# A change to a kernel

A Trainium2 kernel in raw Bass for eight cores. Each change is traced through the code before it is run; then its result is given, and at the end why.

## The inputs

From the reference program:

~~~python
D_MODEL = 1024
BATCH = 8
SEQ = 2048
DEPTH = 2
DEC_BATCH = 128
DEC_SEQ = 1
PAST_LEN = 16384
PAGE_SIZE = 128
N_EVEN = (DEPTH + 1) // 2
N_ODD = DEPTH // 2
D_POOL = D_MODEL // 2
POOL_WINDOWS = (2, 4, 8, 16)
N_POOL_GROUPS = len(POOL_WINDOWS)
POOL_GROUP = D_POOL // N_POOL_GROUPS
POOL_HIST = max(POOL_WINDOWS) - 1
D_CONV = D_MODEL // 2
CONV_WIDTH = 3
CONV_HIST = CONV_WIDTH - 1
D_IN_EVEN = D_POOL + 3 * D_CONV
D_MIX_EVEN = D_POOL + D_CONV
D_GATE = D_MODEL
CHUNK = 128
N_SG_HEADS = 8
SG_HEAD = D_GATE // N_SG_HEADS
D_FF = -(-8 * D_MODEL // (3 * 256)) * 256
EPS = 1e-6
kernel_name = "hybrid_pool_shortconv_chunkgmlp_decode_step"
def setup_inputs(seed: int = 0) -> dict:
    key = jax.random.key(seed)
    ks = jax.random.split(key, 24)
    nrm = lambda k, shape, s: jax.random.normal(k, shape, jnp.float32) * s
    return {
        "x_prompt": nrm(ks[0], (BATCH, SEQ, D_MODEL), 1.0),
        "x_sample": nrm(ks[1], (DEC_BATCH, DEC_SEQ, D_MODEL), 1.0),
        "state_pool": nrm(ks[2], (N_EVEN, DEC_BATCH, POOL_HIST, D_POOL), 1.0),
        "state_conv": nrm(ks[3], (N_EVEN, DEC_BATCH, CONV_HIST, D_CONV), 1.0),
        "norm_mix": 1.0 + nrm(ks[4], (DEPTH, D_MODEL), 0.05),
        "norm_ffn": 1.0 + nrm(ks[5], (DEPTH, D_MODEL), 0.05),
        "norm_final": 1.0 + nrm(ks[6], (D_MODEL,), 0.05),
        "w_in_even": nrm(ks[7], (N_EVEN, D_MODEL, D_IN_EVEN), D_MODEL ** -0.5),
        "w_pool": nrm(ks[8], (N_EVEN, N_POOL_GROUPS, POOL_GROUP, POOL_GROUP), POOL_GROUP ** -0.5),
        "pool_scale": 1.0 + nrm(ks[9], (N_EVEN, D_POOL), 0.1),
        "conv_w": nrm(ks[10], (N_EVEN, CONV_WIDTH, D_CONV), CONV_WIDTH ** -0.5),
        "w_out_even": nrm(ks[11], (N_EVEN, D_MIX_EVEN, D_MODEL), D_MIX_EVEN ** -0.5),
        "w_in_odd": nrm(ks[12], (N_ODD, D_MODEL, 2 * D_GATE), D_MODEL ** -0.5),
        "norm_sg": 1.0 + nrm(ks[13], (N_ODD, D_GATE), 0.05),
        "w_s": nrm(ks[14], (N_ODD, N_SG_HEADS, CHUNK, CHUNK), CHUNK ** -0.5),
        "b_s": 1.0 + nrm(ks[15], (N_ODD, N_SG_HEADS, CHUNK), 0.1),
        "w_out_odd": nrm(ks[16], (N_ODD, D_GATE, D_MODEL), D_GATE ** -0.5),
        "ffn_w_gate": nrm(ks[17], (DEPTH, D_MODEL, D_FF), D_MODEL ** -0.5),
        "ffn_w_up": nrm(ks[18], (DEPTH, D_MODEL, D_FF), D_MODEL ** -0.5),
        "ffn_w_down": nrm(ks[19], (DEPTH, D_FF, D_MODEL), D_FF ** -0.5),
    }
~~~

## The kernel

This version passes the check below. Parts that the changes do not touch are left out, as marked.

~~~python
import contextlib
import numpy as np
import concourse.bass as bass
import concourse.mybir as mybir
from concourse.bass_utils import run_bass_kernel_spmd
F32 = mybir.dt.float32
BF16 = mybir.dt.bfloat16
ALU = mybir.AluOpType
AF = mybir.ActivationFunctionType
AX = mybir.AxisListType
NCORES = 8
D = 1024
KC = 8
SEQ = 2048
NS = 16
T = SEQ + NS
DFF = 2816
NJ = DFF // 128
EPS = 1e-6
WINS = (2, 4, 8, 16)
W = 344
NT = 6
PL = W - NS
TU = ((0, 512), (512, 512), (1024, 512), (1536, 256), (1792, 272))
NB = 17
WSLOT = 4096
NWSLOT = 3
GROUPS = ((8, 8, 6), (6, 8, 8))
def prompt_width(n):
    return PL if n == NT - 1 else W
def ffn_groups(l):
    gs, j = [], 0
    for n in GROUPS[l]:
        gs.append(list(range(j, j + n)))
        j += n
    return gs
def dn_parts(chunks):
    half = (len(chunks) + 1) // 2
    return [chunks[:half], chunks[half:]]
def seven_down_group(l, g):
    return g + 1 < len(GROUPS[l]) and GROUPS[l][g] == 8
# ... lines 42 to 49 left out
    def ffn(l):
        for g, chunks in enumerate(ffn_groups(l)):
            for jj in range(chunks[0] // 2, chunks[-1] // 2 + 1):
                plan.append((f"gu{l}_{jj}", 2 * KC * 256))
            for i, part in enumerate(dn_parts(chunks)):
                plan.append((f"dn{l}_{g}_{i}", len(part) * 1024))
# ... lines 56 to 69 left out
def _kmajor(w):
    C = w.shape[1]
    return w.reshape(KC, 128, C).transpose(1, 0, 2)
# ... lines 73 to 75 left out
    def put(name, arr):
        o, n = offs[name]
        a = np.ascontiguousarray(arr).reshape(128, -1)
        assert a.shape[1] == n, (name, a.shape, n)
        out[:, o:o + n] = a
# ... lines 81 to 93 left out
        for jj in range(NJ // 2):
# ... lines 95 to 109 left out
VC_NMIX = 0
VC_NFFN = 16
VC_NFIN = 32
VC_PSCALE = 40
VC_CONVW = 44
NVEC = 56
def pack_vecs(inp):
    v = np.empty((128, NVEC), np.float32)
    def cols(a):
        return a.reshape(-1, 128).T
    v[:, VC_NMIX:VC_NMIX + 16] = cols(inp["norm_mix"].reshape(-1))
    v[:, VC_NFFN:VC_NFFN + 16] = cols(inp["norm_ffn"].reshape(-1))
    v[:, VC_NFIN:VC_NFIN + 8] = cols(inp["norm_final"])
    v[:, VC_PSCALE:VC_PSCALE + 4] = cols(inp["pool_scale"][0])
    v[:, VC_CONVW:VC_CONVW + 12] = cols(inp["conv_w"][0].reshape(-1))
    return v
class Mark:
    counted = False
    def __init__(self, sem):
        self.sem = sem
        self.value = {}
        self.n = 0
    def inc(self, *key):
        self.n += 1
        assert self.value.setdefault(key, self.n) == self.n, key
        return self.sem, 1
    def at(self, *key):
        return self.sem, self.value[key] if Mark.counted else 1
class Walk:
    def wait_ge(self, *a, **k):
        return self
    then_inc = matmul = activation = tensor_tensor = scalar_tensor_tensor = wait_ge
    tensor_scalar = tensor_reduce = tensor_copy = memset = affine_select = dma_start = wait_ge
def build_program():
    plan, offs, WTOT = weight_plan()
    nc = bass.Bass("TRN2", target_bir_lowering=False, dynamic_dma_scratch_size=8192)
    def din(name, shape):
        return nc.dram_tensor(name, list(shape), F32, kind="ExternalInput").ap()
    def dout(name, shape):
        return nc.dram_tensor(name, list(shape), F32, kind="ExternalOutput").ap()
# ... lines 150 to 166 left out
    d_sums = [nc.dram_tensor(f"h_sums{l}", [128, 36 * W], BF16, kind="Internal").ap() for l in range(2)]
    with contextlib.ExitStack() as st:
        def sb(name, n, dt, parts=128):
            return st.enter_context(nc.sbuf_tensor(name, [parts, n], dt))[:]
        def sem(name):
            return st.enter_context(nc.semaphore(name))
        x = sb("xTs", KC * T, F32)
        h = sb("hTs", KC * T, BF16)
        mix = sb("mix", 8 * T, BF16)
        R1 = sb("R1", 8704, F32)
        ring = [sb(f"wring{i}", WSLOT, BF16) for i in range(NWSLOT)]
        Z = sb("Z", 3840, F32)
# ... lines 179 to 195 left out
        banks = [st.enter_context(nc.psum_tensor(f"bank{i}", [128, 512], F32))[:] for i in range(8)]
        epsc, nhalf = small[:, 33:34], small[:, 32:33]
        def xs(c, n, off=0, w=W):
            return x[:, (n * KC + c) * W + off:(n * KC + c) * W + off + w]
        def hs(k, c0, w):
            return h[:, k * T + c0:k * T + c0 + w]
        def ms(s, c0, w):
            return mix[:, s * T + c0:s * T + c0 + w]
        def vec(i):
            return vecs[:, i:i + 1]
        P = [R1[:, g * (16 + T):(g + 1) * (16 + T)] for g in range(4)]
# ... lines 207 to 236 left out
        SPECIAL = {"v_1": mix[:, 6 * T:6 * T + WSLOT], "u_0": mix[:, 4 * T:4 * T + WSLOT]}
# ... lines 238 to 242 left out
        def wt(name):
            if name in SPECIAL:
                return SPECIAL[name]
            return ring[slot_of[name]][:, 0:offs[name][1]]
        def landed(name):
            if name in SPECIAL:
                return s_own[name], 16
            return s_ring[slot_of[name]], 16 * load_of[name]
        def block_a(l, jj, q, i, k):
            if q in ("A11", "A12", "S1", "A22"):
                o = i * 2048 + ("A11", "A12", "S1", "A22").index(q) * 512 + k * 128
                return wt(f"gu{l}_{jj}")[:, o:o + 128]
            o = (("S2", "S3", "S4").index(q) * 2 + i) * 512 + k * 128
            return sumA[(jj + 1) % 2][:, o:o + 128]
        def block_b(q, p, k):
            if q in ("B11", "B21"):
                return hs(k + 4 * (q == "B21"), 2 * p * W, W)
            if q in ("T1", "B22"):
                return hs(k + 4 * (q == "B22"), (2 * p + 1) * W, W)
            o = (p * 12 + ("T2", "T3", "T4").index(q) * 4 + k) * W
            return hT[:, o:o + W]
        DOWN = [(a + b, p) for a in (0, 2) for (b, p) in ((0, 0), (0, 1), (1, 0), (1, 1), (0, 2), (1, 2))]
        SUMD = [[sumD[i][:, q * 512:(q + 1) * 512] for q in range(3)] for i in range(2)]
        SUMD.append([Zb[:, 6512:7024], Zb[:, 7024:7536], sumE])
        def block_da(l, g, q, mp, k):
            if q in ("A11", "A12", "S1", "A22"):
                o = k * 1024 + (2 * mp + (q in ("S1", "A22"))) * 128
                return wt(f"dn{l}_{g}_{int(q in ('A12', 'A22'))}")[:, o:o + 128]
            return SUMD[mp % 3][("S2", "S3", "S4").index(q)][:, k * 128:(k + 1) * 128]
        def block_db(q, p, k):
            if q in ("B11", "B21"):
                return ms(k + 4 * (q == "B21"), 2 * p * W, W)
            if q in ("T1", "B22"):
                return ms(k + 4 * (q == "B22"), (2 * p + 1) * W, W)
            return block_b(q, p, k)
        def four_sums(p, i):
            return hT[:, (p * 12 + i * 4) * W:(p * 12 + i * 4 + 4) * W].rearrange("p (k t) -> p k t", k=4)
        SEVEN = {1: ("Y", "A11", "B11"), 2: ("X", "A12", "B21"), 6: ("Y", "S2", "T2"), 5: ("Z", "S1", "T1"),
                 7: ("Y", "S3", "T3"), 4: ("Y", "A22", "T4"), 3: ("Z", "S4", "B22")}
        def runs(l, g):
            chunks = ffn_groups(l)[g]
            return [(jj, p) for jj in range(max(chunks[0] // 2, 1), chunks[-1] // 2 + 1) for p in range(NT // 2)]
        s_x = [sem(f"x{n}_landed") for n in range(NT + 1)]
        s_in = {k: sem(f"{k}_landed") for k in ("vecs", "invc", "hp", "hc", "ws00", "wpool", "wsT", "gv", "bs")}
        s_kept = sem("h_sums_kept")
        s_back = [sem(f"h_sums_back{p}") for p in range(NT // 2)]
        s_store = {k: sem(f"{k}_stored") for k in ("ps", "pp", "conv", "v", "y")}
        mm = Mark(sem("product_done"))
# ... lines 291 to 300 left out
        snap, silus, asum, tsum, added, prodv, prodp = (
            Mark(sem("partial_copied")), Mark(sem("silu_of_sum")), Mark(sem("weight_sums")), Mark(sem("h_sums")),
            Mark(sem("partial_added")), Mark(sem("gate_times_up_by_dve")), Mark(sem("gate_times_up_by_pool")))
        sidep, dsum = Mark(sem("h_scaled_by_pool")), Mark(sem("down_weight_sums"))
        msumv, msump = Mark(sem("mix_sums_by_dve")), Mark(sem("mix_sums_by_pool"))
        marks = (sidep, dsum, msumv, msump, snap, silus, asum, tsum, added, prodv, prodp, mm, sqa, root, pcopy, conva, pooled, statea, silu, gelv, gelu, pres, sqv, scaled, convv, diff,
                 xacc, prod, vnorm, biased, gated, setv, sqp, psum, setp, vpow, fin)
        FREED = {"p": (pcopy, "p"), "bx": (convv, "y"), "bc": (convv, "cc"), "bb": (convv, "bb"), "pm": (pooled, "pm"),
# ... lines 309 to 313 left out
        def bank(*key):
            return banks[bank_of.get(key, 0)]
        def backs(l, g):
            return sum(seven_down_group(a, b) for a in range(2) for b in range(3) if (a, b) <= (l, g))
        UNITS = [(g, k) for k in range(NT) for g in (3, 2, 1, 0)]
# ... lines 319 to 331 left out
        def lag_units(it):
            return [it - 3] if it >= 3 else []
        def last_gated(n):
            return next(i for i, (c0, w) in enumerate(TU) if c0 + w >= (n + 1) * W)
        FULL = [(n, 0, W) for n in range(NT)]
        TILES = {"o0": FULL, "d0": FULL, "o1": FULL, "d1": FULL[:-1] + [(NT - 1, 0, 216), (NT - 1, 216, 128)]}
        LAST = len(TILES["d1"]) - 1
        SUMMED = {"o0": KC, "o1": KC, "d0": 6, "d1": 6}
        SIDE0 = (1, 4)
        def side0_of(t):
            return SIDE0 if t < NT - 1 else ()
        def side_of(t):
            return () if t < 3 else (1, 4) if t < LAST - 1 else (1, 4, 6)
        GCOL = {"s0": VC_NMIX, "o0": VC_NFFN, "d0": VC_NMIX + 8, "o1": VC_NFFN + 8}
        def store_last(E, c):
            n, off, w = TILES["d1"][LAST]
            E.wait_ge(*(scaled.at("n", "d1", LAST) if c == 7 else scaled.at("y", LAST, max(
                k for k in range(c + 1) if k not in side_of(LAST)))))
            E.wait_ge(*fin.at(LAST, max(k for k in side_of(LAST) if k <= c)))
            a = (n * KC + c - 1) * W
            def cut(ap):
                return ap[:, a:a + 2 * W].rearrange("p (c t) -> p c t", c=2)[:, :, off:off + w]
            E.dma_start(out=cut(o_y), in_=cut(x)).then_inc(s_store["y"], 16)
        def tensor(E):
# ... lines 356 to 372 left out
            def chain(bk, w, pairs, *key):
                for i, (a, b) in enumerate(pairs):
                    ins = E.matmul(bk[:, 0:w], lhsT=a, rhs=b, start=(i == 0), stop=(i == len(pairs) - 1))
                ins.then_inc(*mm.inc(*key))
            def cols(Wt, c, stride, nk=KC):
                return [Wt[:, k * stride + c:k * stride + c + 128] for k in range(nk)]
# ... lines 379 to 395 left out
            def pool_product(un, nb=8):
                g, k = UNITS[un]
                bk = open_bank("pm", un, nb=nb)
                E.wait_ge(*diff.at(un))
                chain(bk, W, [(wpool[:, g * 128:(g + 1) * 128], ms(g, k * W, W))], "pm", un)
            E.wait_ge(*setp.at("ones"))
            it = 0
            for what, a, b in first_stage():
# ... lines 404 to 416 left out
                else:
                    j, n = a, b
                    Wt = wt(f"in0_conv{j}")
                    for i, part in enumerate(("bx", "bc", "bb")):
                        bk = open_bank(part, j, n)
                        if n == 0 and i == 0:
                            E.wait_ge(*landed(f"in0_conv{j}"))
                        chain(bk, W, [(l_, hs(k, n * W, W)) for k, l_ in enumerate(cols(Wt, i * 128, 384))], part, j, n)
                    if it == 3:
# ... lines 426 to 429 left out
            def out_proj(stage, prefix):
                left = [21, 22, 23] if stage == "o0" else []
                for n in range(NT):
                    for m in range(KC):
# ... lines 434 to 437 left out
                        if n == 0 and m % 4 == 0:
                            E.wait_ge(*landed(f"{prefix}_{m // 4}"))
                        if m == 0 and stage == "o0":
                            E.wait_ge(*convv.at("bb", 3, n))
# ... lines 442 to 448 left out
            def seven(l, u, jj, p, which):
                b, qa, qb = SEVEN[which]
                for i, gu in enumerate("gu"):
                    if which == 1:
                        bk = open_bank("Y" + gu, l, jj, p, at=2 * (u % 2) + i)
                    elif which == 2:
                        bk = open_bank("X" + gu, l, jj, p, at=4 + i)
                    elif which == 5:
                        bk = open_bank("Z" + gu, l, jj, p, at=6 + i)
                    else:
                        bk = bank(b + gu, l, jj, p)
                    if which in (6, 7, 4):
                        E.wait_ge(*snap.at({6: "a", 7: "b", 4: "c"}[which], i, l, jj, p))
                    if which == 3:
                        E.wait_ge(*added.at("22", i, l, jj, p))
                    if which == 1 and i == 0 and p == 0:
                        E.wait_ge(*landed(f"gu{l}_{jj}"))
                    if which == 6 and i == 0 and p == 0:
                        E.wait_ge(*asum.at(l, jj, 4))
                    if which == 6 and i == 0 and jj == 1:
                        E.wait_ge(*tsum.at(l, p, 4))
                    g = next(g for g, cs in enumerate(ffn_groups(l)) if 2 * jj in cs)
                    if which == 6 and i == 0 and g and 2 * jj == ffn_groups(l)[g][0] and seven_down_group(l, g - 1):
                        E.wait_ge(s_back[p], 16 * backs(l, g - 1))
                    for k in range(4):
                        ins = E.matmul(bk[:, 0:W], lhsT=block_a(l, jj, qa, i, k), rhs=block_b(qb, p, k),
                                       start=(k == 0 and which in (1, 2, 5)), stop=(k == 3), skip_group_check=True)
                    ins.then_inc(*mm.inc(which, i, l, jj, p))
            def seven_down(l, g, u, w, which):
                b, qa, qb = SEVEN[which]
                last = ffn_groups(l)[g][-1] // 2
                for i in range(2):
                    v = 2 * w + i
                    mp, p = DOWN[v]
                    if which == 1:
                        bk = open_bank("YD", l, g, v, at=2 * (u % 2) + i)
                    elif which == 2:
                        bk = open_bank("XD", l, g, v, at=4 + i)
                    elif which == 5:
                        bk = open_bank("ZD", l, g, v, at=6 + i)
                    else:
                        bk = bank(b + "D", l, g, v)
                    if which in (6, 7, 4, 3):
                        E.wait_ge(*xacc.at({6: "D1", 7: "D6", 4: "D7", 3: "D5"}[which], l, g, v))
                    if v == 0 and which in (1, 2):
                        E.wait_ge(*landed(f"dn{l}_{g}_{which - 1}"))
                    if mp == 0 and which == 1:
                        E.wait_ge(*prodv.at("21", l, last - 2, p))
                        E.wait_ge(*prodp.at("11", l, last - 2, p))
                    if mp == 0 and which == 2:
                        E.wait_ge(*prodv.at("21", l, last, p))
                        E.wait_ge(*prodp.at("11", l, last, p))
                    if which == 6:
                        E.wait_ge(*dsum.at(l, g, mp, 4))
                    if mp == 0 and which == 6:
                        E.wait_ge(*(msump if p == 2 else msumv).at(l, g, p, 2))
                    if mp == 0 and which == 7:
                        E.wait_ge(*msump.at(l, g, p, 3))
                    if mp == 0 and which == 4:
                        E.wait_ge(*(msump if p else msumv).at(l, g, p, 4))
                    for k in range(4):
                        ins = E.matmul(bk[:, 0:W], lhsT=block_da(l, g, qa, mp, k), rhs=block_db(qb, p, k),
                                       start=(k == 0 and which in (1, 2, 5)), stop=(k == 3), skip_group_check=True)
                    ins.then_inc(*mm.inc("D", which, l, g, v))
            def down(l, g, stage, tiles, units, t, m, at=None):
                n, off, w = tiles[t]
                chunks = ffn_groups(l)[g]
                bk = open_bank("x", stage, t, m, nb=6, at=at)
                if t == 0 and m == 0:
                    E.wait_ge(*landed(f"dn{l}_{g}_0"))
                    E.wait_ge(*landed(f"dn{l}_{g}_1"))
                if m == 0 and off == 0 and n % 2 == 0:
                    E.wait_ge(*prodv.at("21", l, units[-1][0], n // 2))
                    E.wait_ge(*prodp.at("11", l, units[-1][0], n // 2))
                if m == 0 and off == 0 and n % 2 == 1:
                    E.wait_ge(*prodv.at("12", l, units[-1][0], n // 2))
                    E.wait_ge(*prodp.at("22", l, units[-1][0], n // 2))
                pairs = []
                for i, part_ in enumerate(dn_parts(chunks)):
                    Wt = wt(f"dn{l}_{g}_{i}")
                    for o, c in enumerate(part_):
                        pairs.append((Wt[:, o * 1024 + m * 128:o * 1024 + (m + 1) * 128],
                                      ms(c - chunks[0], n * W + off, w)))
                chain(bk, w, pairs, "x", stage, t, m)
            def ffn(l, before):
                u0 = 0
                for g, chunks in enumerate(ffn_groups(l)):
                    if g == 0:
                        Wt = wt(f"gu{l}_0")
                        for n in range(NT):
                            for ch in range(2):
                                for i, gu in enumerate(("g", "up")):
                                    bk = open_bank(gu, l, 0, n, ch, nb=6)
                                    if n == 0 and ch == 0 and i == 0:
                                        E.wait_ge(*landed(f"gu{l}_0"))
                                    if ch == 0 and i == 0:
                                        E.wait_ge(*scaled.at("n", before, n))
# ... lines 546 to 555 left out
                        seven(l, 0, *units[0], 1)
                    for u, (jj, p) in enumerate(units, u0):
                        for which in (2, 6, 5, 7):
                            seven(l, u, jj, p, which)
                        if u + 1 < u0 + len(units):
                            seven(l, u + 1, *units[u + 1 - u0], 1)
                        elif seven_down_group(l, g):
                            seven_down(l, g, u + 1, 0, 1)
                        else:
                            for m in range(2):
                                down(l, g, stage, tiles, units, 0, m, at=2 * ((u + 1) % 2) + m)
                        for which in (4, 3):
                            seven(l, u, jj, p, which)
                    if seven_down_group(l, g):
                        u0 += len(units)
                        for w in range(len(DOWN) // 2):
                            for which in (2, 6, 5, 7):
                                seven_down(l, g, u0, w, which)
                            u0 += 1
                            if 2 * w + 2 < len(DOWN):
                                seven_down(l, g, u0, w + 1, 1)
                            else:
# ... lines 578 to 589 left out
            for i in range(NB):
                nt = 128 if i < 16 else NS
                for hf in range(2):
                    bk = open_bank("v", i, hf, nb=6)
                    if i == 0:
                        E.wait_ge(*landed(f"v_{hf}"))
                    if i == 3 and hf == 0:
                        ones_product("d0", NT - 1)
# ... lines 598 to 607 left out
            for hh in range(8):
                Wt = wt(f"u_{hh // 4}")
                for i, (c0, w) in enumerate(TU):
                    bk = open_bank("u", hh, i, nb=6)
                    if hh % 4 == 0 and i == 0:
                        E.wait_ge(*landed(f"u_{hh // 4}"))
                    chain(bk, w, [(l_, hs(k, c0, w)) for k, l_ in enumerate(cols(Wt, (hh % 4) * 128, 512))], "u", hh, i)
                    bk = open_bank("gm", hh, i, nb=6)
# ... lines 616 to 635 left out
            def squares0(n):
                if n >= 1:
                    E.wait_ge(*mm.at("n", "s0", n - 1))
                E.wait_ge(s_x[n], 16)
                for c in (0, 1, 3, 4, 6):
                    if n == 0 and c == 4:
                        E.wait_ge(s_x[NT], 16)
                    E.activation(out=sq0[c], in_=xs(c, n), func=AF.Square).then_inc(*sqa.inc("s0", n, c))
            def make_root(stage, n, w=W, to=None):
                bk = bank("n", stage, n)[:, 0:w]
                E.wait_ge(*mm.at("n", stage, n))
                E.activation(out=bk, in_=bk, func=AF.Ln, bias=epsc).then_inc(*root.inc("ln", stage, n))
                E.wait_ge(*root.at("ln", stage, n))
                if to is not None:
                    E.activation(out=to[:, 0:w], in_=bk, func=AF.Exp, scale=-0.5).then_inc(*root.inc("side", stage, n))
                E.activation(out=bk, in_=bk, func=AF.Exp, scale=-0.5).then_inc(*root.inc("n", stage, n))
            def pool_scale(un):
                g, k = UNITS[un]
                E.wait_ge(*mm.at("pm", un))
                E.activation(out=ms(g, k * W, W), in_=bank("pm", un)[:, 0:W], func=AF.Copy,
                             scale=vec(VC_PSCALE + g)).then_inc(*pooled.inc("pm", un))
# ... lines 657 to 731 left out
            def side_root(t):
                if t >= 2 and side_of(t - 2):
                    E.wait_ge(*fin.at(t - 2, side_of(t - 2)[-1]))
                make_root("d1", t, TILES["d1"][t][2], rsb[t % 2] if side_of(t) else None)
# ... lines 736 to 760 left out
            def copy_part(name, i, l, u, units, which):
                jj, p = units[u]
                t = part["abc".index(name) * 2 + i]
                if u:
                    free = {"a": prodp.at("11", l, *units[u - 1]), "b": prodv.at("12", l, *units[u - 1]),
                            "c": prodp.at("22", l, *units[u - 1])}[name]
                    E.wait_ge(*free)
                E.wait_ge(*mm.at(which, i, l, jj, p))
                E.activation(out=t, in_=bank("Y" + "gu"[i], l, jj, p)[:, 0:W],
                             func=AF.Copy).then_inc(*snap.inc(name, i, l, jj, p))
            def silu_part(to, l, jj, p):
                t = part[{"11": 0, "12": 2, "22": 4}[to]]
                E.wait_ge(*added.at(to, 0, l, jj, p))
                E.activation(out=t, in_=t, func=AF.Silu).then_inc(*silus.inc(to, l, jj, p))
# ... lines 775 to 841 left out
        def vector(E):
            def scale(stage, n, c):
                if c == 0:
                    E.wait_ge(*root.at("n", stage, n))
                ins = E.scalar_tensor_tensor(out=hs(c, n * W, W), in0=xs(c, n), scalar=vec(GCOL[stage] + c),
                                             in1=bank("n", stage, n)[:, 0:W], op0=ALU.mult, op1=ALU.mult)
                ins.then_inc(*(scaled.inc("n", stage, n) if c == KC - 1 else scaled.inc(stage, n, c)))
            def finish(t, c):
                if c in side_of(t):
                    return
                n, off, w = TILES["d1"][t]
                if c == 0:
                    E.wait_ge(*root.at("n", "d1", t))
                E.scalar_tensor_tensor(out=xs(c, n, off, w), in0=xs(c, n, off, w), scalar=vec(VC_NFIN + c),
                                       in1=bank("n", "d1", t)[:, 0:w], op0=ALU.mult, op1=ALU.mult).then_inc(
                                           *(scaled.inc("n", "d1", t) if c == KC - 1 else scaled.inc("y", t, c)))
            def pool_diff(un):
                g, k = UNITS[un]
                wdw, c0, pw = WINS[g], k * W, prompt_width(k)
                S = prb[un % 2]
# ... lines 862 to 930 left out
            pool_diff(23)
            def add_x(stage, t, m):
                n, off, w = TILES.get(stage, FULL)[t]
                E.wait_ge(*mm.at("x", stage, t, m))
                E.tensor_tensor(out=xs(m, n, off, w), in0=bank("x", stage, t, m)[:, 0:w], in1=xs(m, n, off, w),
                                op=ALU.add).then_inc(*xacc.inc("x", stage, t, m))
            def x_tiles(stage, hold=6, done=0):
                todo = []
                for t in range(len(TILES[stage])):
                    for m in range(KC):
                        if t and m == hold:
                            todo += [(t - 1, c) for c in range(KC) if stage != "d0" or c not in side0_of(t - 1)]
                        if t or m >= done:
                            add_x(stage, t, m)
                        if m != hold:
                            for (tt, c) in todo[:2]:
                                finish(tt, c) if stage == "d1" else scale(stage, tt, c)
                            del todo[:2]
                return todo
            def h_sums(l, p):
                def four(k0, n):
                    return h.rearrange("p (k t) -> p k t", k=KC)[:, k0:k0 + 4, n * W:(n + 1) * W]
                def t_(i):
                    return four_sums(p, i)
                b11, b12, b21, b22 = four(0, 2 * p), four(0, 2 * p + 1), four(4, 2 * p), four(4, 2 * p + 1)
                E.wait_ge(*scaled.at("n", "o0" if l == 0 else "o1", 2 * p + 1))
                E.tensor_tensor(out=t_(1), in0=b22, in1=b12, op=ALU.subtract).then_inc(*tsum.inc(l, p, 3))
                E.wait_ge(*mm.at("up", l, 0, 2 * p + 1, 1))
                E.wait_ge(*tsum.at(l, p, 3))
                E.tensor_tensor(out=b12, in0=b12, in1=b11, op=ALU.subtract).then_inc(*tsum.inc(l, p, 1))
                E.wait_ge(*tsum.at(l, p, 1))
                E.tensor_tensor(out=t_(0), in0=b22, in1=b12, op=ALU.subtract).then_inc(*tsum.inc(l, p, 2))
                E.wait_ge(*tsum.at(l, p, 2))
                E.tensor_tensor(out=t_(2), in0=b21, in1=t_(0), op=ALU.subtract).then_inc(*tsum.inc(l, p, 4))
            def add_down(l, g, w, which):
                for v in (2 * w, 2 * w + 1):
                    mp, p = DOWN[v]
                    b, r, c = {1: "Y00", 2: "X00", 6: "Y01", 5: "Z11", 7: "Y11", 4: "Y10", 3: "Z01"}[which]
                    to = xs(2 * mp + int(r), 2 * p + int(c))
                    E.wait_ge(*mm.at("D", which, l, g, v))
                    if which in (2, 7, 3):
                        E.wait_ge(*xacc.at({2: "D1", 7: "D5", 3: "D6"}[which], l, g, v))
                    E.tensor_tensor(out=to, in0=bank(b + "D", l, g, v)[:, 0:W], in1=to,
                                    op=ALU.add).then_inc(*xacc.inc(f"D{which}", l, g, v))
            def mix_sums(l, g, p):
                mix3 = mix.rearrange("p (k t) -> p k t", k=8)
                b11, b12, b21, b22 = (mix3[:, k0:k0 + 4, n * W:(n + 1) * W] for k0 in (0, 4) for n in (2 * p, 2 * p + 1))
                E.wait_ge(*msump.at(l, g, p, 3))
                E.tensor_tensor(out=b12, in0=b12, in1=b11, op=ALU.subtract).then_inc(*msumv.inc(l, g, p, 1))
                E.wait_ge(*msumv.at(l, g, p, 1))
                E.tensor_tensor(out=four_sums(p, 0), in0=b22, in1=b12, op=ALU.subtract).then_inc(*msumv.inc(l, g, p, 2))
                if p == 0:
                    E.wait_ge(*msumv.at(l, g, p, 2))
                    E.tensor_tensor(out=four_sums(p, 2), in0=b21, in1=four_sums(p, 0),
                                    op=ALU.subtract).then_inc(*msumv.inc(l, g, p, 4))
            def add_part(to, i, l, jj, p, which, copied):
                t = part[{"11": 0, "12": 2, "22": 4}[to] + i]
                E.wait_ge(*mm.at(which, i, l, jj, p))
                E.wait_ge(*snap.at(copied, i, l, jj, p))
                to_ = bank("Yu", l, jj, p)[:, 0:W] if (to, i) == ("12", 1) else t
                E.tensor_tensor(out=to_, in0=bank(("X" if to == "11" else "Z") + "gu"[i], l, jj, p)[:, 0:W], in1=t,
                                op=ALU.add).then_inc(*added.inc(to, i, l, jj, p))
            def ffn(l, before, todo):
                for g, chunks in enumerate(ffn_groups(l)):
# ... lines 995 to 1011 left out
                    stage = f"d{l}" if tail else f"d{l}_{g}"
                    for u, (jj, p) in enumerate(units):
                        for i in range(2):
                            add_part("11", i, l, jj, p, 2, "a")
                        for i in range(2):
                            add_part("22", i, l, jj, p, 5, "c")
                        if seven_down_group(l, g) and jj == units[-1][0] and p:
                            mix_sums(l, g, p - 1)
                        if u + 1 == len(units) and seven_down_group(l, g):
                            add_down(l, g, 0, 1)
                        elif u + 1 == len(units):
                            for m in range(2):
                                add_x(stage, 0, m)
                        E.wait_ge(*mm.at(4, 1, l, jj, p))
                        E.wait_ge(*silus.at("21", l, jj, p))
                        E.tensor_tensor(out=ms(2 * jj + 1 - c0, 2 * p * W, W), in0=bank("Yu", l, jj, p)[:, 0:W], in1=part[6],
                                        op=ALU.mult).then_inc(*prodv.inc("21", l, jj, p))
                        add_part("12", 0, l, jj, p, 3, "b")
                        E.wait_ge(*prodv.at("21", l, jj, p))
                        add_part("12", 1, l, jj, p, 3, "b")
                        E.wait_ge(*silus.at("12", l, jj, p))
                        E.wait_ge(*added.at("12", 1, l, jj, p))
                        E.tensor_tensor(out=ms(2 * jj - c0, (2 * p + 1) * W, W), in0=bank("Yu", l, jj, p)[:, 0:W],
                                        in1=part[2], op=ALU.mult).then_inc(*prodv.inc("12", l, jj, p))
                    if tail:
                        todo = x_tiles(stage, 4 if l else 6, 2)
                    elif seven_down_group(l, g):
                        for w in range(len(DOWN) // 2):
                            for which in (2, 6, 5, 7):
                                add_down(l, g, w, which)
                            if 2 * w + 2 < len(DOWN):
                                add_down(l, g, w + 1, 1)
                            for which in (4, 3):
                                add_down(l, g, w, which)
# ... lines 1046 to 1104 left out
        def gpsimd(E):
            def load(name):
                o, n = offs[name]
                E.dma_start(out=wt(name), in_=d_w[:, o:o + n]).then_inc(landed(name)[0], 16)
            def pool_sum(un):
                g, k = UNITS[un]
# ... lines 1111 to 1186 left out
            def h_sides(t):
                for c in side0_of(t):
                    E.wait_ge(*root.at("side", "d0", t))
                    E.wait_ge(*pres.at("d0", t, c))
                    E.tensor_tensor(out=hs(c, t * W, W), in0=xgain[t % 2 * 2 + SIDE0.index(c)], in1=rsb[t % 2],
                                    op=ALU.mult).then_inc(*sidep.inc(t, c))
            def y_sides(t):
                n, off, w = TILES["d1"][t]
                for c in side_of(t):
                    E.wait_ge(*root.at("side", "d1", t))
                    E.wait_ge(*pres.at(t, c))
                    E.tensor_tensor(out=xs(c, n, off, w), in0=xs(c, n, off, w), in1=rsb[t % 2][:, 0:w],
                                    op=ALU.mult).then_inc(*fin.inc(t, c))
            ring_ahead = ringed.index("gu0_1")
            def ring_next(*after):
                if ring_at[0] < len(ringed):
                    E.wait_ge(*mm.at(*after))
                    load(ringed[ring_at[0]])
                    ring_at[0] += 1
            ring_at = [ring_ahead]
            def weight_sums(l, jj, steps):
                slot = wt(f"gu{l}_{jj}").rearrange("p (i q c) -> p i q c", i=2, q=4)
                to = sumA[(jj + 1) % 2].rearrange("p (q i c) -> p q i c", q=3, i=2)
                a11, a12, a21, a22 = (slot[:, :, q, :] for q in range(4))
                for step in steps:
                    if step == 3:
                        E.wait_ge(*landed(f"gu{l}_{jj}"))
                        if jj >= 3:
                            E.wait_ge(*mm.at(3, 1, l, jj - 2, NT // 2 - 1))
                        E.tensor_tensor(out=to[:, 1], in0=a11, in1=a21, op=ALU.subtract).then_inc(*asum.inc(l, jj, 3))
                    elif step == 1:
                        E.wait_ge(*asum.at(l, jj, 3))
                        E.tensor_tensor(out=a21, in0=a21, in1=a22, op=ALU.add).then_inc(*asum.inc(l, jj, 1))
                    elif step == 2:
                        E.wait_ge(*asum.at(l, jj, 1))
                        E.tensor_tensor(out=to[:, 0], in0=a21, in1=a11, op=ALU.subtract).then_inc(*asum.inc(l, jj, 2))
                    else:
                        E.wait_ge(*asum.at(l, jj, 2))
                        E.tensor_tensor(out=to[:, 2], in0=a12, in1=to[:, 0],
                                        op=ALU.subtract).then_inc(*asum.inc(l, jj, 4))
            def down_weight_sums(l, g, mp, steps):
                half = [wt(f"dn{l}_{g}_{i}").rearrange("p (k c) -> p k c", k=4) for i in range(2)]
                a11, a21, a12, a22 = (h_[:, :, (2 * mp + r) * 128:(2 * mp + r + 1) * 128] for h_ in half for r in range(2))
                to = [q.rearrange("p (k c) -> p k c", k=4) for q in SUMD[mp % 3]]
                for step in steps:
                    if step == 3:
                        if mp == 0:
                            E.wait_ge(*landed(f"dn{l}_{g}_0"))
                        if mp == 3:
                            E.wait_ge(*mm.at("D", 3, l, g, DOWN.index((0, NT // 2 - 1))))
                        E.tensor_tensor(out=to[1], in0=a11, in1=a21, op=ALU.subtract).then_inc(*dsum.inc(l, g, mp, 3))
                    elif step == 1:
                        if mp == 0:
                            E.wait_ge(*landed(f"dn{l}_{g}_1"))
                        E.wait_ge(*dsum.at(l, g, mp, 3))
                        E.tensor_tensor(out=a21, in0=a21, in1=a22, op=ALU.add).then_inc(*dsum.inc(l, g, mp, 1))
                    elif step == 2:
                        E.wait_ge(*dsum.at(l, g, mp, 1))
                        E.tensor_tensor(out=to[0], in0=a21, in1=a11, op=ALU.subtract).then_inc(*dsum.inc(l, g, mp, 2))
                    else:
                        E.wait_ge(*dsum.at(l, g, mp, 2))
                        E.tensor_tensor(out=to[2], in0=a12, in1=to[0],
                                        op=ALU.subtract).then_inc(*dsum.inc(l, g, mp, 4))
            def mix_sums(l, g, p, step):
                mix3 = mix.rearrange("p (k t) -> p k t", k=8)
                last = ffn_groups(l)[g][-1] // 2
                b11, b12, b21, b22 = (mix3[:, k0:k0 + 4, n * W:(n + 1) * W] for k0 in (0, 4) for n in (2 * p, 2 * p + 1))
                if step == 3:
                    if p == 0:
                        E.wait_ge(s_kept, 48 * (l + 1))
                    E.wait_ge(*mm.at(4, 1, l, last, p))
                    E.wait_ge(*prodp.at("22", l, last, p))
                    E.wait_ge(*prodv.at("12", l, last, p))
                    E.tensor_tensor(out=four_sums(p, 1), in0=b22, in1=b12, op=ALU.subtract).then_inc(*msump.inc(l, g, p, 3))
                elif step == 1:
                    E.wait_ge(*msump.at(l, g, p, 3))
                    E.tensor_tensor(out=b12, in0=b12, in1=b11, op=ALU.subtract).then_inc(*msump.inc(l, g, p, 1))
                elif step == 2:
                    E.wait_ge(*msump.at(l, g, p, 1))
                    E.tensor_tensor(out=four_sums(p, 0), in0=b22, in1=b12, op=ALU.subtract).then_inc(*msump.inc(l, g, p, 2))
                else:
                    E.wait_ge(*(msump if p == 2 else msumv).at(l, g, p, 2))
                    E.tensor_tensor(out=four_sums(p, 2), in0=b21, in1=four_sums(p, 0),
                                    op=ALU.subtract).then_inc(*msump.inc(l, g, p, 4))
            def times(to, l, jj, p, c0):
                i, s, n = {"11": (0, 2 * jj, 2 * p), "22": (4, 2 * jj + 1, 2 * p + 1)}[to]
                E.wait_ge(*silus.at(to, l, jj, p))
                E.wait_ge(*added.at(to, 1, l, jj, p))
                E.tensor_tensor(out=ms(s - c0, n * W, W), in0=part[i], in1=part[i + 1],
                                op=ALU.mult).then_inc(*prodp.inc(to, l, jj, p))
            def ffn(l):
                for g, chunks in enumerate(ffn_groups(l)):
# ... lines 1279 to 1284 left out
                    for jj, p in runs(l, g):
# ... lines 1286 to 1288 left out
                        if p == 0 and jj > max(c0 // 2, 1):
                            ring_next(3, 1, l, jj - 1, NT // 2 - 1)
                        if jj < last:
                            first = jj == max(c0 // 2, 1)
                            weight_sums(l, jj + 1, (((), (3, 1), (2, 4)) if first else ((3, 1), (2,), (4,)))[p])
                        elif fast:
                            down_weight_sums(l, g, 0, ((3,), (1, 2), (4,))[p])
                        times("22", l, jj, p, c0)
                    ring_next(3, 1, l, last, NT // 2 - 1)
                    if fast:
                        mix_sums(l, g, 1, 4)
                        down_weight_sums(l, g, 1, (3, 1, 2, 4))
                        for step in (3, 1, 2, 4):
                            mix_sums(l, g, 2, step)
                        down_weight_sums(l, g, 2, (3, 1, 2, 4))
                        weight_sums(l, last + 1, (3, 1))
                        down_weight_sums(l, g, 3, (3, 1, 2, 4))
                        weight_sums(l, last + 1, (2, 4))
                    elif g + 1 < len(GROUPS[l]):
                        weight_sums(l, last + 1, (3, 1, 2, 4))
# ... lines 1309 to 1344 left out
        def sync(E):
# ... lines 1346 to 1363 left out
            def keep_sums(l):
                for p in range(NT // 2):
                    E.wait_ge(*tsum.at(l, p, 4))
                    E.dma_start(out=d_sums[l][:, p * 12 * W:(p + 1) * 12 * W],
                                in_=hT[:, p * 12 * W:(p + 1) * 12 * W]).then_inc(s_kept, 16)
                for g in range(len(GROUPS[l])):
                    for p in range(NT // 2 if seven_down_group(l, g) else 0):
                        E.wait_ge(*mm.at("D", 4, l, g, DOWN.index((3, p))))
                        E.wait_ge(s_kept, 48 * (l + 1))
                        E.dma_start(out=hT[:, p * 12 * W:(p + 1) * 12 * W],
                                    in_=d_sums[l][:, p * 12 * W:(p + 1) * 12 * W]).then_inc(s_back[p], 16)
# ... lines 1375 to 1412 left out
_NC_CACHE = {}
def _get_program():
    if "nc" not in _NC_CACHE:
        _NC_CACHE["nc"] = build_program()
    return _NC_CACHE["nc"]
def _feat_major(a):
    n = a.shape[0]
    return a.T.reshape(KC, 128, n).transpose(1, 0, 2)
def kernel(x_prompt, x_sample, state_pool, state_conv, norm_mix, norm_ffn, norm_final,
# ... lines 1422 to 1457 left out
    R = res.results
# ... lines 1459 to 1479 left out
~~~

## The check

Each version is built for the chip and then run in the instruction-level simulator with its race detector on. The run must end, and the outputs must be finite and agree with the reference within bounds. A version can fail by a data race, a semaphore race, a deadlock, NaN or inf, wrong values, a read of memory that it has not written, or a refusal by the build. The simulator fills memory that was never written with NaN and refuses most reads of bytes that still belong to an earlier tile. The race detector takes semaphore waits and drains, with what follows from them, as order. Queue order serves between TensorE's matmuls and transposes, except in the row-tile case below; on another engine it does not order a compute instruction's write after an earlier compute instruction's read, whatever the distance. It also counts as data races, when nothing orders them, two engines on one PSUM bank and 32-partition quadrant, reads included; two matmuls from different row tiles of one tiling mode into one bank and quadrant; and two Pool instructions in which different Q7 cores both read or both write the same 16 partitions, the cores being counted from each operand's start partition. A wait on an engine's compute instruction covers its earlier compute instructions. Most reads of SBUF or PSUM bytes last written under another tensor's name are refused, padding included.

## Change 1, to the kernel above

~~~diff
--- before.py
+++ after.py
@@ -261,7 +261,8 @@
                 return hs(k + 4 * (q == "B22"), (2 * p + 1) * W, W)
             o = (p * 12 + ("T2", "T3", "T4").index(q) * 4 + k) * W
             return hT[:, o:o + W]
-        DOWN = [(a + b, p) for a in (0, 2) for (b, p) in ((0, 0), (0, 1), (1, 0), (1, 1), (0, 2), (1, 2))]
+        DOWN = [(1, 0), (1, 1), (0, 2), (1, 2), (2, 0), (2, 1), (3, 0), (3, 1), (2, 2), (3, 2)]
+        FIRST = [next(v for v, (_, q) in enumerate(DOWN) if q == p) for p in range(NT // 2)]
         SUMD = [[sumD[i][:, q * 512:(q + 1) * 512] for q in range(3)] for i in range(2)]
         SUMD.append([Zb[:, 6512:7024], Zb[:, 7024:7536], sumE])
         def block_da(l, g, q, mp, k):
@@ -492,19 +493,20 @@
                         E.wait_ge(*xacc.at({6: "D1", 7: "D6", 4: "D7", 3: "D5"}[which], l, g, v))
                     if v == 0 and which in (1, 2):
                         E.wait_ge(*landed(f"dn{l}_{g}_{which - 1}"))
-                    if mp == 0 and which == 1:
+                    new = v == FIRST[p]
+                    if new and which == 1:
                         E.wait_ge(*prodv.at("21", l, last - 2, p))
                         E.wait_ge(*prodp.at("11", l, last - 2, p))
-                    if mp == 0 and which == 2:
+                    if new and which == 2:
                         E.wait_ge(*prodv.at("21", l, last, p))
                         E.wait_ge(*prodp.at("11", l, last, p))
                     if which == 6:
                         E.wait_ge(*dsum.at(l, g, mp, 4))
-                    if mp == 0 and which == 6:
+                    if new and which == 6:
                         E.wait_ge(*(msump if p == 2 else msumv).at(l, g, p, 2))
-                    if mp == 0 and which == 7:
+                    if new and which == 7:
                         E.wait_ge(*msump.at(l, g, p, 3))
-                    if mp == 0 and which == 4:
+                    if new and which == 4:
                         E.wait_ge(*(msump if p else msumv).at(l, g, p, 4))
                     for k in range(4):
                         ins = E.matmul(bk[:, 0:W], lhsT=block_da(l, g, qa, mp, k), rhs=block_db(qb, p, k),
@@ -559,8 +561,6 @@
                             seven(l, u, jj, p, which)
                         if u + 1 < u0 + len(units):
                             seven(l, u + 1, *units[u + 1 - u0], 1)
-                        elif seven_down_group(l, g):
-                            seven_down(l, g, u + 1, 0, 1)
                         else:
                             for m in range(2):
                                 down(l, g, stage, tiles, units, 0, m, at=2 * ((u + 1) % 2) + m)
@@ -568,6 +568,11 @@
                             seven(l, u, jj, p, which)
                     if seven_down_group(l, g):
                         u0 += len(units)
+                        for t, b in ((1, 4), (2, 2 * ((u0 + 1) % 2)), (3, 6)):
+                            if t == 3:
+                                seven_down(l, g, u0, 0, 1)
+                            for m in range(2):
+                                down(l, g, stage, tiles, units, t, m, at=b + m)
                         for w in range(len(DOWN) // 2):
                             for which in (2, 6, 5, 7):
                                 seven_down(l, g, u0, w, which)
@@ -972,17 +977,18 @@
                         E.wait_ge(*xacc.at({2: "D1", 7: "D5", 3: "D6"}[which], l, g, v))
                     E.tensor_tensor(out=to, in0=bank(b + "D", l, g, v)[:, 0:W], in1=to,
                                     op=ALU.add).then_inc(*xacc.inc(f"D{which}", l, g, v))
-            def mix_sums(l, g, p):
+            def mix_sums(l, g, p, late=False):
                 mix3 = mix.rearrange("p (k t) -> p k t", k=8)
                 b11, b12, b21, b22 = (mix3[:, k0:k0 + 4, n * W:(n + 1) * W] for k0 in (0, 4) for n in (2 * p, 2 * p + 1))
+                if late:
+                    E.wait_ge(*msumv.at(l, g, p, 2))
+                    E.tensor_tensor(out=four_sums(p, 2), in0=b21, in1=four_sums(p, 0),
+                                    op=ALU.subtract).then_inc(*msumv.inc(l, g, p, 4))
+                    return
                 E.wait_ge(*msump.at(l, g, p, 3))
                 E.tensor_tensor(out=b12, in0=b12, in1=b11, op=ALU.subtract).then_inc(*msumv.inc(l, g, p, 1))
                 E.wait_ge(*msumv.at(l, g, p, 1))
                 E.tensor_tensor(out=four_sums(p, 0), in0=b22, in1=b12, op=ALU.subtract).then_inc(*msumv.inc(l, g, p, 2))
-                if p == 0:
-                    E.wait_ge(*msumv.at(l, g, p, 2))
-                    E.tensor_tensor(out=four_sums(p, 2), in0=b21, in1=four_sums(p, 0),
-                                    op=ALU.subtract).then_inc(*msumv.inc(l, g, p, 4))
             def add_part(to, i, l, jj, p, which, copied):
                 t = part[{"11": 0, "12": 2, "22": 4}[to] + i]
                 E.wait_ge(*mm.at(which, i, l, jj, p))
@@ -1015,11 +1021,9 @@
                             add_part("11", i, l, jj, p, 2, "a")
                         for i in range(2):
                             add_part("22", i, l, jj, p, 5, "c")
-                        if seven_down_group(l, g) and jj == units[-1][0] and p:
-                            mix_sums(l, g, p - 1)
-                        if u + 1 == len(units) and seven_down_group(l, g):
-                            add_down(l, g, 0, 1)
-                        elif u + 1 == len(units):
+                        if seven_down_group(l, g) and jj == units[-1][0] and p == 1:
+                            mix_sums(l, g, 0)
+                        if u + 1 == len(units):
                             for m in range(2):
                                 add_x(stage, 0, m)
                         E.wait_ge(*mm.at(4, 1, l, jj, p))
@@ -1036,6 +1040,13 @@
                     if tail:
                         todo = x_tiles(stage, 4 if l else 6, 2)
                     elif seven_down_group(l, g):
+                        for t in (1, 2, 3):
+                            if t < 3:
+                                mix_sums(l, g, 2 - t, t == 2)
+                            else:
+                                add_down(l, g, 0, 1)
+                            for m in range(2):
+                                add_x(stage, t, m)
                         for w in range(len(DOWN) // 2):
                             for which in (2, 6, 5, 7):
                                 add_down(l, g, w, which)
@@ -1230,14 +1241,16 @@
                 to = [q.rearrange("p (k c) -> p k c", k=4) for q in SUMD[mp % 3]]
                 for step in steps:
                     if step == 3:
-                        if mp == 0:
+                        if mp == 1:
                             E.wait_ge(*landed(f"dn{l}_{g}_0"))
                         if mp == 3:
                             E.wait_ge(*mm.at("D", 3, l, g, DOWN.index((0, NT // 2 - 1))))
                         E.tensor_tensor(out=to[1], in0=a11, in1=a21, op=ALU.subtract).then_inc(*dsum.inc(l, g, mp, 3))
                     elif step == 1:
+                        if mp == 1:
+                            E.wait_ge(*landed(f"dn{l}_{g}_1"))
                         if mp == 0:
-                            E.wait_ge(*landed(f"dn{l}_{g}_1"))
+                            E.wait_ge(*mm.at("x", f"d{l}_{g}", 3, 1))
                         E.wait_ge(*dsum.at(l, g, mp, 3))
                         E.tensor_tensor(out=a21, in0=a21, in1=a22, op=ALU.add).then_inc(*dsum.inc(l, g, mp, 1))
                     elif step == 2:
@@ -1292,14 +1305,16 @@
                             first = jj == max(c0 // 2, 1)
                             weight_sums(l, jj + 1, (((), (3, 1), (2, 4)) if first else ((3, 1), (2,), (4,)))[p])
                         elif fast:
-                            down_weight_sums(l, g, 0, ((3,), (1, 2), (4,))[p])
+                            down_weight_sums(l, g, 1, ((3,), (1, 2), (4,))[p])
                         times("22", l, jj, p, c0)
                     ring_next(3, 1, l, last, NT // 2 - 1)
                     if fast:
+                        mix_sums(l, g, 2, 3)
                         mix_sums(l, g, 1, 4)
-                        down_weight_sums(l, g, 1, (3, 1, 2, 4))
-                        for step in (3, 1, 2, 4):
-                            mix_sums(l, g, 2, step)
+                        mix_sums(l, g, 2, 1)
+                        mix_sums(l, g, 2, 2)
+                        down_weight_sums(l, g, 0, (3, 1, 2, 4))
+                        mix_sums(l, g, 2, 4)
                         down_weight_sums(l, g, 2, (3, 1, 2, 4))
                         weight_sums(l, last + 1, (3, 1))
                         down_weight_sums(l, g, 3, (3, 1, 2, 4))
~~~

### Trace

1. Hunks in order.
 - `DOWN` goes from 12 to 10 entries, dropping (0,0) and (0,1). `FIRST` is new: index of the first entry for each p.
 - `seven_down`: the `mp == 0` guards become `new = v == FIRST[p]`, over the waits on `prodv`, `prodp`, `msumv`, `msump`.
 - PE `ffn`: the last unit always issues plain `down` for tile 0, m 0 and 1. After the units come `down` tiles 1, 2, 3 (m 0, 1) on banks 4/5, 2*((u0+1)%2)+m and 6/7, with `seven_down(…, 0, 1)` before tile 3.
 - DVE `mix_sums` gets `late`. p=0 runs in unit p==1 and p=1 runs after the units; step 4 of p=0 is late. `add_x` for tiles 0 to 3 is added.
 - Pool: `down_weight_sums` runs mp=1 first, and mp=0 later with a wait on `mm.at("x", …, 3, 1)`. Steps of `mix_sums(2)` are moved among the other calls, still in the order 3, 1, 2, 4.

2. `DOWN` coverage. The list is v0 (1,0), v1 (1,1), v2 (0,2), v3 (1,2), v4 (2,0), v5 (2,1), v6 (3,0), v7 (3,1), v8 (2,2), v9 (3,2). `FIRST` is [0, 1, 2]. The missing (0,0) and (0,1) are output rows 0 and 1 of tiles 0 to 3, exactly the eight plain products. Coverage is complete. `range(len(DOWN) // 2)` gives 5 trips, w=4 covering v8 and v9, on PE and DVE alike.

3. Moved waits. For p=0 and p=1 the first use is w=0, so `new` fires there; for p=2 it fires at v2. `DOWN.index((3, p))` in `keep_sums` finds 6, 7, 9, each the last entry of its p. `DOWN.index((0, 2))` is 2, so mp=3's wait for slot 0 of `SUMD` has a producer. Nothing is lost here.

4. Weights changed in place: does a plain product read an altered block? `down` reads columns m*128 of both parts for m = 0, 1, which are mp=0's a11, a21, a12, a22. Only a21 is overwritten, by step 1. For mp=0 that step now follows `E.wait_ge(*mm.at("x", f"d{l}_{g}", 3, 1))`, the last plain product. The earlier ones finish before it, since the Trainium skill's TensorE page states that matmuls start and complete in program order. mp=1's sums, which run earlier, touch columns 256 to 511 only. Closed by that wait.

5. Deadlock question. PE reaches (x,3,1) without needing `dsum` of mp=0: the only `seven_down` call before it has `which` 1. Which 6 of w=0 needs `dsum(…,1,4)`, issued by Pool during the last units, and `msumv` step 2 of p=0 and p=1, issued by DVE in the units and at t=1. Which 4 of p=0 needs `msumv` 4, issued at t=2, before DVE's `add_x(stage, 3, …)`. For p=1 it needs `msump` 4, issued by Pool before `down_weight_sums(l, g, 0, …)`. mp=0's sums come before `mix_sums(l, g, 2, 4)` and need only (x,3,1). No cycle appears on the printed lines.

6. The activations: does a plain product read an altered mix block? `down` takes `ms(c - chunks[0], n * W + off, w)`, slots 0 to 7 of tile n. DVE's `mix_sums(l, g, p)` unpacks `(k0, n)` as (0,2p), (0,2p+1), (4,2p), (4,2p+1), so b12 is slots 0 to 3 of tile 2p+1. It runs `E.tensor_tensor(out=b12, in0=b12, in1=b11, op=ALU.subtract)` in place. For p=0 that is tile 1; for p=1 it is tile 3. Both tiles are now inputs of plain products that need the raw b12. Tiles 0 and 2 keep their bytes, because b11 and b21 are only read.

7. Tile 1, with numbers for layer 0, group 0 (chunks 0 to 7, last jj = 3). DVE executes `mix_sums(l, g, 0)` in unit (3,1), writing columns 344 to 687 of slots 0 to 3. PE issues `down(… t=1 …)` after unit (3,2), whose which 3 waits `added.at("22", i, l, 3, 2)`, a DVE instruction later than that write. A wait on an engine's compute instruction covers its earlier compute instructions, so the write is ordered before the read. The product is therefore A11·(B12 − B11) + A12·B22 for m=0: the term A11·B11 is missing. For m=1 the term A21·B11 is missing. `add_x(stage, 1, m)` adds this to x rows 0 and 1 of tile 1, and no printed line adds the term back. That is wrong on every schedule.

8. Tile 3. DVE's `mix_sums(l, g, 1)` is now the first thing after its unit loop. Its write of b12 (columns 1032 to 1375, slots 0 to 3) waits only on `msump.at(l, g, 1, 3)`. Pool issues that after `mm.at(4, 1, l, 3, 1)`, which says nothing of PE's tile-3 product.
 In the other direction, PE's tile 3 waits `prodv.at("12", l, 3, 1)` and `prodp.at("22", l, 3, 1)`, both earlier than the DVE write.

9. Could a bank wait order them? `open_bank` is partly left out, but what each bank last held is visible. Banks 4/5 held X of unit (3,2), whose reader is `added` "11". The tile-2 banks held Y of that unit, whose last DVE reader is `prodv` "12", just before `mix_sums(l, g, 1)`. The `seven_down(…, 0, 1)` banks 2*(u0%2) held tile 0, read by `add_x(stage, 0, m)` inside the last unit. Banks 6/7 held Z, whose last reader is `added` "12". All these DVE instructions precede the subtraction, so none covers it. `seven_down` w=0 which 1 waits `prodv`/`prodp` of jj=1, earlier still. The first PE wait on `msumv` of p=1 is which 6 of w=0, after tile 3.
 So the DVE write and the PE reads of the same mix bytes have no order either way.

10. Remaining places. `late` on p=0 reads b21 and `four_sums(0, 0)` after `msumv` 2, with raw slots 4 to 7 of tile 0 untouched. Its output `four_sums(0, 2)` is read by PE only after `msumv` 4. `add_down` for mp=1 writes x rows 2 and 3 while `add_x` writes rows 0 and 1, so they are disjoint. Pool's `mix_sums(2, 1)` alters tile 5, which no plain product reads. Operands are of kinds the kernel already uses, all in SBUF or PSUM for DVE and in SBUF for Pool.

11. Weighing. Two faults come from one cause: the plain products read b12 after, or while, DVE replaces it by b12 − b11. Tile 1 gives ordered but wrong data, seen only when outputs are compared. Tile 3 is an unordered write against reads in the first fast group of layer 0, which the race detector meets during the run, whatever the timing. The forecast is a data race on mix tile 3, with wrong values behind it.

Verdict before the run: it fails with a data race (chance of passing: 4 in 100).

### Result

The version failed with a data race.

~~~text
RaceCondition: Single-core race (core 0)
READ(mix) without proper synchronization with prior op WRITE(mix) which is DVE instruction #396, but this READ is only synchronized with DVE instructions through #395.
Prior Instruction I-14088 : DVE TensorTensor out=[dt.bfloat16@mix_set+1032:[[16512, 128], [2064, 4], [1, 344]]] in=[dt.bfloat16@mix_set+1032:[[16512, 128], [2064, 4], [1, 344]], dt.bfloat16@mix_set+688:[[16512, 128], [2064, 4], [1, 344]]] op=AluOpType.subtract  update:S[mix_sums_by_dve]++1
Current Instruction I-2460 :  PE Matmult out=[dt.float32@bank6_set:[[512, 128], [1, 344]]] in=[dt.bfloat16@mix_set+1032:[[16512, 128], [1, 344]], dt.bfloat16@wring2_set:[[4096, 128], [1, 128]]] start_tensor_calc=True stop_tensor_calc=False tile_size=(128, 128) tile_position=(0, 0) 
  F
~~~

## Trying a fix

Steps 8 and 9 found the reported pair: READ(mix) is PE I-2460, tile 3 at +1032 into bank6, against DVE #396, I-14088; its wait reaches only #395. The message is cut at "F". Step 7's tile 1 needs the same cure: in-place subtraction only after that tile's second plain product.

~~~diff
--- before.py
+++ after.py
@@ -1022,6 +1022,4 @@
                         for i in range(2):
                             add_part("22", i, l, jj, p, 5, "c")
-                        if seven_down_group(l, g) and jj == units[-1][0] and p == 1:
-                            mix_sums(l, g, 0)
                         if u + 1 == len(units):
                             for m in range(2):
@@ -1042,10 +1040,9 @@
                     elif seven_down_group(l, g):
                         for t in (1, 2, 3):
-                            if t < 3:
-                                mix_sums(l, g, 2 - t, t == 2)
-                            else:
+                            if t == 3:
                                 add_down(l, g, 0, 1)
                             for m in range(2):
                                 add_x(stage, t, m)
+                            mix_sums(l, g, int(t == 3), t == 2)
                         for w in range(len(DOWN) // 2):
                             for which in (2, 6, 5, 7):
~~~

Each subtraction now follows `add_x(stage, t, 1)`, whose wait on `mm` covers both plain products of tile 1 or 3. PE needs `msumv` only at which 6 of w=0, after tile 3, and Pool's wait in `mix_sums(l, g, 1, 4)` comes after everything PE needs for tile 3, so no cycle appears. The risk is a second fault hidden by the first: bank parity in left-out lines, or `sumD[1]` written earlier than before. A pass is likely. Chance of passing: 80 in 100.

The patched version passed the check.

The pass confirms that both in-place subtractions are ordered after their plain products, with outputs inside the bounds; the patched version was not run on a chip. It cures the fault and keeps the plain products, but gives up the p=0 subtraction's place inside the units. The forecast's "only at which 6" is too narrow: for p=0 which 4 also waits `msumv`, step 4, likewise after tile 3. Its bank-parity risk was a guess at left-out lines.

## Why change 1 failed

The check's rule for two engines decides the case: a semaphore wait, with what follows from it, must order a write and a read of the same bytes. Before the change no plain `down` product ran in a fast group. PE's only reads of b12 there were as T1, which want the difference and come after the wait on step 2 of the sums.

A chip can be harmed: engines synchronise only through semaphores, as the Trainium skill says, so DVE's write may land first, and that order is bad, since the plain product needs raw b12; with the read first the product is right. Tile 1, by the code, was wrong although ordered; the failing run stopped at the race, before any outputs were compared.

The trace in hindsight. Steps 8 and 9 decided it, and they hold. The failing run settles that no unseen wait in `open_bank`, partly left out in step 9, ordered the pair. Step 7's tile-1 fault was never reported by a run; in the patched version b12 of tile 1 stays raw until (x,1,1), and the outputs agree. Step 5's freedom from deadlock was not tested to the end by the failing run; the patched version, with the DVE sums moved later, ran to its end.

To carry over. When a change adds readers of raw operands beside a scheme that forms sums in place, list each in-place write of those buffers and find the wait that holds it until the new reader has finished.
